# A change to a kernel

A Trainium2 kernel in raw Bass. Each change is traced through the code before it is run; then its result is given, and at the end why.

## The inputs

From the reference program:

~~~python
D_MODEL = 1024
BATCH = 1
SEQ = 512
DEPTH = 2
GRID_W = 64
CTX_LEN = 256
D_MIX = D_MODEL
HEAD_DIM = 64
POOL_GROUPS = 4
POOL_WINDOWS = (2, 4, 8, 16)
POOL_DIM = D_MIX // 4
POOL_GROUP_DIM = POOL_DIM // POOL_GROUPS
NA_HEADS = (D_MIX - POOL_DIM) // 2 // HEAD_DIM
NA_DIM = NA_HEADS * HEAD_DIM
NA_KH = 8
NA_KW = 16
RET_HEADS = (D_MIX - POOL_DIM - NA_DIM) // HEAD_DIM
RET_DIM = RET_HEADS * HEAD_DIM
RET_CHUNK = 128
D_FF = 2816
CONV_W = 3
ROPE_BASE = 10000.0
ROT_QUARTER = HEAD_DIM // 4
EPS = 1e-6
NEG_INF = -1e30
IN_SIZES = (POOL_DIM, NA_DIM, NA_DIM, NA_DIM, RET_DIM, RET_DIM, RET_DIM, RET_DIM)
IN_DIM = sum(IN_SIZES)
SPLIT_POINTS = tuple(int(s) for s in np.cumsum(IN_SIZES)[:-1])
DEPTH_2 = 1
MEM_TOKENS = 256
MLA_HEADS = 8
MLA_NOPE = 64
MLA_ROPE = 32
MLA_V = 64
MLA_Q_RANK = 256
MLA_KV_RANK = 128
Q_BLOCK = 128
HY_WIDTH = D_MODEL - MLA_HEADS * MLA_V
HY_ORDER = 2
HY_DIRS = 2
HY_BANDS = 16
HY_EMB = 1 + 2 * HY_BANDS
HY_FFN = 64
HY_TARGET = 1e-2
OFF_Q = 0
def setup_inputs(seed=0):
    out = dict(first_inputs(seed))
    for name, value in second_inputs(seed + 1).items():
        if name != "x":
            out[name + "_2"] = value
    return out
def setup_inputs(seed=0):
    import zlib
    import numpy as np
    out = dict(_drawn_inputs(seed))
    spreads = {}
    factors = {'norm1_g': 3.088,
     'na_rpb': 8.0,
     'ret_gn_g': 7.065,
     'norm2_g': 2.959,
     'conv_b': 2.903,
     'q_norm_g_2': 3.444,
     'hy_freq_2': 5.769,
     'attn_out_g_2': 3.779,
     'hy_out_g_2': 3.539,
     'cross_norm_g_2': 8.0,
     'mem_norm_g_2': 8.0,
     'ffn_norm_g_2': 2.827,
     'b_route_group_2': 23.953,
     'b_route_expert_2': 14.23,
     'final_norm_g_2': 7.795}
    for name, (base, spread) in spreads.items():
        noise = np.random.default_rng([zlib.crc32(name.encode()), seed]).standard_normal(out[name].shape)
        drawn = base * np.exp(spread * noise) if base else spread * noise
        out[name] = __import__('jax').numpy.asarray(drawn.astype(out[name].dtype))
    for name, factor in factors.items():
        out[name] = (out[name] * factor).astype(out[name].dtype)
    return out
~~~

## The kernel

This version passes the check below. Parts that the changes do not touch are left out, as marked.

~~~python
import contextlib
import dataclasses
import math
import numpy as np
import concourse.bass as bass
from concourse import mybir
from concourse.alu_op_type import AluOpType as ALU
F32 = mybir.dt.float32
F32R = mybir.dt.float32r
ACT = mybir.ActivationFunctionType
AX = mybir.AxisListType.X
P = 128
D = 1024
KT = D // P
S = 512
CTX = 256
T = S + CTX
DEPTH = 2
# ... lines 19 to 21 left out
HEAD = 64
# ... lines 23 to 39 left out
MOD_CONTEXT, MOD_SECOND = 24, 32
# ... lines 41 to 43 left out
POOL, NAQ, NAK, RQ, RK, GATE, NAV, RV, NPX = 0, 2, 5, 8, 11, 14, 17, 20, 23
MIXED = (0, 1, 2, 3, 4, 8, 9, 10)
MQ, MKV, MKR, HY = 0, 2, 3, 4
def strip_plan():
# ... lines 48 to 51 left out
    modulation = [(("w_mod", l), r(D), r(c, c + 256)) for l in range(DEPTH) for c in range(0, 6 * D, 256)]
# ... lines 53 to 86 left out
        self.at, self.n = {}, 0
    def add(self, name, count):
        self.at[name] = self.n
# ... lines 90 to 103 left out
def pack_vectors(x):
# ... lines 105 to 126 left out
    bias = np.concatenate([x["b_route_group_2"][0], x["b_route_expert_2"][0]])
# ... lines 128 to 130 left out
def constants():
# ... lines 132 to 158 left out
    for q in range(64, 96):
        first = q < 80
# ... lines 161 to 188 left out
    group = np.zeros((P, P))
# ... lines 190 to 242 left out
        self.sem = nc.alloc_semaphore(name)
        self.base = self.n = 0
    def up(self, by=1):
        self.n += by
        return self.sem
    def at(self, k):
        return self.base + k
# ... lines 250 to 260 left out
        self.partitions, self.width, self.first = partitions, width, first
# ... lines 262 to 265 left out
        self.first = 0 if need_ctx else CTX
# ... lines 267 to 275 left out
        for a, z, to, s in self.segments:
# ... lines 277 to 281 left out
        for a, z, to, s in self.segments:
# ... lines 283 to 332 left out
        self.done, self.ready, self.sined = b.sig("features_done"), b.sig("reduced"), b.sig("sined")
# ... lines 334 to 436 left out
class MemoryNorm:
    offset = 0
    def __init__(self, b, rooms, memory, squares, rstd, token_rstd):
        self.b, self.rooms, self.memory, self.squares, self.rstd, self.token_rstd = b, rooms, memory, squares, rstd, token_rstd
        self.areas = [b.bank(7, 256), b.bank(6)]
        self.token_area = b.bank(7)[:, 256:258]
    def of(self, k):
# ... lines 444 to 463 left out
    def on_scalar(self, act):
        b = self.b
        act.wait_ge(b.sig("summed").sem, b.sig("summed").at(1))
        for root, area in ((self.rstd[0], self.areas[0]), (self.token_rstd, self.token_area), (self.rstd[1], self.areas[1])):
            act.activation(root, area, ACT.Sqrt, scale=1.0 / D, bias=EPS).then_inc(b.sig("rooted").up(), 1)
# ... lines 469 to 473 left out
def tiles_in(width, *areas):
    return [a[:, i * width:(i + 1) * width] for a in areas for i in range(a.shape[1] // width)]
# ... lines 476 to 480 left out
class ModulationProducts:
    def __init__(self, b, first, count, bank, partial, resident=None):
        self.b, self.first, self.count, self.partial, self.resident = b, first, count, partial, resident
# ... lines 484 to 487 left out
    def products(self, pe, n):
        b = self.b
        if self.resident:
            area, landed = self.resident[n]
            pe.wait_ge(landed, 16)
# ... lines 493 to 502 left out
        mm.then_inc(b.done.up(), 1)
# ... lines 504 to 508 left out
    def copy(self, act, n):
        act.wait_ge(self.b.done.sem, self.ends[n])
# ... lines 511 to 519 left out
    def finish(self, dve):
        b, vstep = self.b, self.b.sig("vector_step")
        dve.wait_ge(self.summed.sem, self.summed.at(self.count))
        ps = self.sums_ps[:, 0:4 * self.count].rearrange("p (m s) -> p m s", s=2)
# ... lines 524 to 534 left out
class Builder:
    def __init__(self, nc, t, out):
# ... lines 537 to 539 left out
        def alloc(name, cols, twin=False):
            at = (nc.sbuf_base + 31) // 32 * 32
            area = nc.alloc_sbuf_tensor(name, [P, cols], F32)[:, :]
# ... lines 543 to 548 left out
        self.big = alloc("big", 17664, twin=True)
# ... lines 550 to 555 left out
        self.small = alloc("small", 128)
        self.work = alloc("work", 10872, twin=True)
        self.ps = nc.alloc_psum_tensor("ps", [P, 4096], F32)[:, :]
        self.ident = self.base[:, 0:P]
        self.ones = self.base[:, P:2 * P]
        self.group = self.base[:, 2 * P:3 * P]
        self.freq_w = self.base[:, 3 * P:3 * P + 2]
        self.rank = self.base[:, 3 * P + 2:3 * P + 10]
        self.earlier = self.base[:, 3 * P + 10:4 * P + 10]
# ... lines 565 to 570 stand in the diff
        self.cond_kept = self.small[:, 104:120].rearrange("p (k s) -> p k s", k=KT)
        self.x = self.h[:, :, 0:S]
        self.issued = 0
        self.ahead = self.turn = 0
        self.freed_at = []
        self.ramp, self.ramp_landed = self.work[:, 9728:10370], nc.alloc_semaphore("ramp_landed")
        self.hyena_landed = nc.alloc_semaphore("hyena_landed")
# ... lines 578 to 593 stand in the diff
    def bank(self, b, width=512, rows=P, first=0):
        return self.ps[first:first + rows, b * 512:b * 512 + width]
    def load_strips(self, sp, most=RING):
        until = min(len(self.freed_at) + most, STRIPS)
        for i in range(self.issued, until):
            if i >= RING:
                sp.wait_ge(self.done.sem, self.freed_at[i - RING])
            slot = i % RING
            sp.dma_start(self.ring[:, slot * STRIP:slot * STRIP + WIDTH[i]],
                         self.t["stream"][i, :, 0:WIDTH[i]]).then_inc(self.landed[slot], 16)
        self.issued = until
    def strip(self, pe, i):
        pe.wait_ge(self.landed[i % RING], 16 * (i // RING + 1))
# ... lines 607 to 619 left out
        self.ahead = count
# ... lines 621 to 640 left out
    def load(self, items):
        landed = self.sig("inputs_landed")
        with self.stage() as block:
            @block.scalar
            def _(act):
                for dst, src in items:
                    act.dma_start(dst, src).then_inc(landed.up(16), 16)
                act.wait_ge(landed.sem, landed.now())
        done, taken = self.done, self.sig("taken_by_vector")
    def project(self, units, strips, finish, sources, banks_each=1, prefetch=None, deferred=None, add=None, gpsimd=None,
                early=None, following_strip=False, loads=None, following_halves=False, after=None, beside=None, tiles_ahead=0):
        first = len(self.freed_at)
        done, taken = self.done, self.sig("taken_by_vector")
# ... lines 654 to 656 left out
        ahead, self.ahead = self.ahead, 0
        last_unit = {s: i for i, u in enumerate(units) for s in u.need}
        ends, evicted = [], []
# ... lines 660 to 688 left out
        with self.stage() as block:
            @block.tensor
            def _(pe):
                seen_strips, seen_tiles = 0, 0
                for i, u in enumerate(units):
# ... lines 694 to 701 left out
                    for j, tile in enumerate(u.tiles):
                        mine = j * len(u.need) // terms
                        if u.need[mine] >= seen_strips:
                            seen_strips += 1
                            if seen_strips > ahead:
                                pe.wait_ge(strip_low.sem, strip_low.at(seen_strips - ahead))
# ... lines 708 to 717 left out
                        if j == terms - 1 or (j + 1) * len(u.need) // terms != mine:
                            mm.then_inc(done.up(), 1)
# ... lines 720 to 732 left out
            def _(dve):
                def take(i):
                    if not units[i].carry:
                        dve.wait_ge(done.sem, ends[i])
# ... lines 737 to 741 left out
                def split_strip(s):
                    n, i = WIDTH[first + s], first + s
                    dve.wait_ge(strip_high.sem, strip_high.at(s + 1 - ahead))
# ... lines 745 to 757 left out
            def _(act):
                def split_strip(s):
                    if s >= 2:
                        act.wait_ge(done.sem, self.freed_at[first + s - 2])
# ... lines 762 to 770 left out
                def take(i):
                    if add:
                        if not units[i].carry:
                            act.wait_ge(taken.sem, taken.at(evicted[i]))
# ... lines 775 to 778 left out
        self.ahead = int(following_strip)
    def attention(self, heads, nq, width, depth, q, k, v, outs, scale, tmp, modulation=None, prefetch=None, ahead=0, normed_pairs=None, paired=None,
# ... lines 781 to 787 left out
        units = heads * nq
        span = 2 * nq if paired else nq
        group = 2 if paired else 1
        pbuf = [tmp[:, i * width:(i + 1) * width] for i in range(4)]
# ... lines 792 to 811 left out
        with self.stage() as block:
            @block.tensor
            def _(pe):
# ... lines 815 to 832 left out
                def values(g):
                    members = range(g * group, (g + 1) * group)
                    pe.wait_ge(copied.sem, copied.at((g + 1) * group))
# ... lines 836 to 871 left out
            def _(dve):
                def top(u):
                    b = u % 4
                    dve.wait_ge(scored.sem, scored.at(u + 1))
                    settle(dve, dve.reduce_max(stat[:, 0, b:b + 1], spsum[b], AX), vstep)
                    dve.tensor_scalar(stat[:, 1, b:b + 1], stat[:, 0, b:b + 1], -scale, None, ALU.mult).then_inc(tk.up(), 1)
                def normalise(u):
                    b = u % 4
                    dve.wait_ge(exped.sem, exped.at(u + 1))
                    settle(dve, dve.reciprocal(stat[:, 3, b:b + 1], stat[:, 2, b:b + 1]), vstep)
                    dve.tensor_scalar(pbuf[b], pbuf[b], stat[:, 3, b:b + 1], None, ALU.mult).then_inc(normed.up(), 1)
                def store(s):
                    dve.wait_ge(valued.sem, valued.at((s + 1) * span // group))
                    if paired:
                        dve.tensor_copy(paired.tile(s), opsum[s % len(opsum)][:, 0:nq * P]).then_inc(stored.up(), 1)
                        return
                    for n in range(n_out):
# ... lines 889 to 896 stand in the diff
                        store(u // span - 1)
                    if u - 1 in piece_at:
# ... lines 899 to 906 left out
                if modulation:
                    modulation.finish(dve)
            @block.scalar
            def _(act):
# ... lines 911 to 917 left out
                def copy(u):
                    act.wait_ge(turned.sem, turned.at(u + 1))
                    if u >= 4:
                        act.wait_ge(valued.sem, valued.at((u - 4) // group + 1))
# ... lines 922 to 929 left out
                for u in range(units):
# ... lines 931 to 937 left out
                    if u in piece_at:
                        n, value, high = strip_pieces[piece_at[u]]
                        act.wait_ge(self.landed[n % RING], 16 * (n // RING + 1))
# ... lines 941 to 952 left out
    def start(self):
        landed, done = self.sig("inputs_landed"), self.sig("conditioned")
        zeroed = self.sig("zeroed")
        self.first_modulation = [(self.big[:, i * STRIP:(i + 1) * STRIP], self.nc.alloc_semaphore(f"first_modulation_landed_{i}")) for i in range(MOD_FIRST)]
        with self.stage() as block:
            @block.sync
            def _(sp):
# ... lines 960 to 964 left out
                sp.dma_start(self.small[:, 48:48 + 4 * EDGE], self.t["edges"]).then_inc(self.edges_landed, 16)
            @block.scalar
            def _(act):
                for dst, src in ((self.vec, self.t["vectors"]), (self.base, self.t["base"])):
                    act.dma_start(dst, src).then_inc(landed.up(16), 16)
                act.wait_ge(landed.sem, landed.now())
                act.wait_ge(zeroed.sem, zeroed.at(1))
                act.activation(self.cond_kept, self.v("c", 0, 16).rearrange("p (k s) -> p k s", s=2), ACT.Silu)
                act.activation(self.cond[:, :, 0:2], self.v("c", 0, 16).rearrange("p (k s) -> p k s", s=2), ACT.Silu).then_inc(done.up(), 1)
                act.wait_ge(done.sem, done.now())
            @block.vector
            def _(dve):
                dve.memset(self.cond, 0.0).then_inc(zeroed.up(), 1)
    def modulation(self):
        work = ModulationProducts(self, 0, MOD_FIRST, self.bank(0), tiles_in(256, self.work[:, 0:512]), self.first_modulation)
# ... lines 980 to 996 left out
    def input_projection(self, l, need_ctx):
        px = self.big[:, 0:NPX * T].rearrange("p (n t) -> p n t", n=NPX)
        self.px = px
        w = self.work
        rooms = list(zip(tiles_in(T + 2, w[:, 0:KT * (T + 2)]), tiles_in(T + 2, self.xn)))
        deferred = Deferred(self, l, 0, True, w[:, 6160:9232], w[:, 9232:10000], rooms)
        whole = [need_ctx or NAK <= m < RQ or RK <= m < GATE or NAV <= m for m in range(NPX)]
        units = [Unit([m // 2], halves(m), range(KT), P, T + 2 if whole[m] else S + 2, first=0 if whole[m] else CTX) for m in range(NPX)]
        bias = self.small[:, 0:2 * NPX].rearrange("p (m s) -> p m s", s=2)
        def finish(dve, m, ps):
            x, rstd = CTX if whole[m] else 0, deferred.rstd
            dve.tensor_copy(bias[:, m, :], ps[:, x + S:x + S + 2])
            if whole[m]:
                dve.tensor_tensor(px[:, m, S:T], ps[:, 0:CTX], rstd[:, S:T], ALU.mult)
            if NAQ <= m < RQ or NAV <= m < RV:
# ... lines 1012 to 1031 stand in the diff
        runs = [(0, S, EDGE), (S, T, EDGE + S + EDGE)] if need_ctx else [(0, S, EDGE)]
        width = runs[-1][2] + runs[-1][1] - runs[-1][0] + EDGE
        settle(pool, pool.memset(padded[:, 0:width], 0.0), step)
        for a, b, o in runs:
            settle(pool, pool.tensor_copy(padded[:, o:o + b - a], px[:, n, a:b]), step)
        lo, hi = 1, width
        settle(pool, pool.tensor_tensor(sums[0][:, 1:width], padded[:, 0:width - 1], padded[:, 1:width], ALU.add), step)
        for level in range(2 + 2 * n):
# ... lines 1040 to 1044 left out
            group = level - 2 * n
# ... lines 1046 to 1051 left out
        for a, b, _ in runs:
            settle(pool, pool.tensor_tensor(px[:, n, a:b], padded[:, a:b], px[:, n, a:b], ALU.subtract), step)
    def neighbourhood(self, l, need_ctx):
        px = self.px
        w = self.work
        self.rope_table = self.high[1][:, 0:1024]
        values_of = self.xn[:, 0:15 * 384].rearrange("p (n c) -> p n c", n=15)
        self.va, self.vr = values_of[:, 0:9, :], values_of[:, 9:15, :]
        va = self.va
# ... lines 1061 to 1071 stand in the diff
        turned, copied, valued, stored = self.sig("turned"), self.sig("turned_copied"), self.sig("valued"), self.sig("stored")
        vstep, zeroed = self.sig("vector_step"), self.sig("zeroed")
        units, ahead = 12, 4
        bias_in = [self.sig(f"bias_landed_{i}") for i in range(ahead)]
        pbuf = [a.rearrange("p (e k) -> p e k", e=2) for a in tiles_in(1024, w[:, 0:3072], self.high[0][:, 0:1024])]
# ... lines 1077 to 1092 stand in the diff
                def scores(u):
                    p, i = divmod(u, 4)
# ... lines 1095 to 1097 left out
                    for out, first in ((slice(0, 256), a), (slice(256, 512), S)):
                        for e in range(2):
                            mm = pe.matmul(sps[u % 2][e][:, out], px[half[e], NAQ + p, i * P:(i + 1) * P], px[half[e], NAK + p, first:first + 256],
# ... lines 1101 to 1110 left out
                def values(u):
                    p, i = divmod(u, 4)
                    pe.wait_ge(copied.sem, copied.at(2 * u + 2))
                    if i == 0 and p >= len(yps):
                        pe.wait_ge(stored.sem, stored.at(p - len(yps) + 1))
                    for t, v in enumerate(local[i] + [va[:, 7], va[:, 8]]):
                        for e in range(2):
                            h = 2 * p + e
                            mm = pe.matmul(yps[p % len(yps)][half[e], i * P:(i + 1) * P], v[:, h * 64:(h + 1) * 64], pt[:, u % 2, e, t, :],
                                           start=i == 0 and t == 0, stop=i == 3 and t == 3)
# ... lines 1121 to 1126 stand in the diff
                        part = turning[n % 4][:, p * P:(p + 1) * P]
                        if tile == NAV:
                            mm = pe.transpose(part, px[:, tile + p, a:a + P], self.ident)
                        else:
                            mm = pe.matmul(part, px[:, tile + p, a:a + P], centring, start=True, stop=True)
                    mm.then_inc(values_turned.up(), 1)
                def mix_pool(n):
                    pe.wait_ge(tk.sem, tk.at(2 * (units - 1 + n)))
# ... lines 1135 to 1148 stand in the diff
                for u in range(units):
                    if u + 3 < units:
                        scores(u + 3)
                    if u >= units - 2:
                        mix_pool(u - units + 2)
                    for n in share[u][0:2]:
                        modulation.products(pe, n)
                    turn(u)
                    for n in share[u][2:]:
                        modulation.products(pe, n)
                    if u >= 1:
                        values(u - 1)
                if modulation:
                    modulation.sum(pe, modulation.count - 1)
# ... lines 1163 to 1182 stand in the diff
                        pool.tensor_scalar(pbuf[u % 4][:, e, :], pbuf[u % 4][:, e, :], stat[:, u % 4, 2, e:e + 1], None, ALU.mult).then_inc(normed.up(), 1)
            @block.vector
# ... lines 1185 to 1195 stand in the diff
                        dve.reduce_max(stat[:, u % 4, 0, e:e + 1], pbuf[u % 4][:, e, :], AX, negate=True).then_inc(tk.up(), 1)
                def invert(u):
                    dve.wait_ge(exped.sem, exped.at(2 * u + 2))
                    dve.reciprocal(stat[:, u % 4, 2, :], stat[:, u % 4, 1, :]).then_inc(inverted.up(), 1)
                def store(p):
                    dve.wait_ge(valued.sem, valued.at(4 * p + 4))
                    dve.tensor_copy(px[:, NAQ + p, 0:S].rearrange("p (r h c) -> p h r c", r=8, h=8),
                                    yps[p % len(yps)].rearrange("p (h r c) -> p h r c", h=8, r=8)).then_inc(stored.up(), 1)
                def rotate(step):
                    i, part = divmod(step, 3)
                    tile, swapped = px[:, RQ + i, 0:S], px[:, NAV + i, 0:S]
                    if part == 0:
                        dve.tensor_tensor(swapped, swapped, sin, ALU.mult).then_inc(rotated.up(), 1)
                    elif part == 1:
                        dve.tensor_tensor(tile, tile, cos, ALU.mult).then_inc(rotated.up(), 1)
# ... lines 1211 to 1227 stand in the diff
                        for step in range((u - 2) * 18 // (units - 2), (u - 1) * 18 // (units - 2)):
                            rotate(step)
                    if u % 4 == 1 and u >= 4:
                        store(u // 4 - 1)
# ... lines 1232 to 1238 stand in the diff
            @block.scalar
            def _(act):
                def exponentials(u):
                    for e in range(2):
                        act.wait_ge(tk.sem, tk.at(2 * u + e + 1))
# ... lines 1244 to 1250 stand in the diff
                    for e in range(2):
                        act.wait_ge(turned.sem, turned.at(2 * u + e + 1))
                        act.activation(pt[:, u % 2, e], tps[e].rearrange("p (t q) -> p t q", t=4), ACT.Copy).then_inc(copied.up(), 1)
                def copy_values(n):
# ... lines 1255 to 1261 stand in the diff
                    for n in share[u][0:2]:
                        modulation.copy(act, n)
                    copies(u)
                    if u + 3 < units:
                        exponentials(u + 3)
                    for n in share[u][2:]:
                        modulation.copy(act, n)
    def context_attention(self):
        px, va = self.px, self.va
        def rows(h):
            return slice(64 * (h % 2), 64 * (h % 2) + 64)
        self.attention(
# ... lines 1274 to 1279 left out
            modulation=ModulationProducts(self, MOD_CONTEXT, MOD_SECOND - MOD_CONTEXT, self.bank(5), tiles_in(256, self.work[:, 9216:9728])),
# ... lines 1281 to 1283 left out
    def retention(self, l, need_ctx):
        px, vr = self.px, self.vr
        w = self.work
        at = [0]
# ... lines 1288 to 1298 left out
        at[0] = 1560
# ... lines 1300 to 1308 left out
        landed, vstep = self.sig("inputs_landed"), self.sig("vector_step")
# ... lines 1310 to 1318 left out
        tps = [self.bank(6, 384), self.bank(7, 384)]
        sps = [self.bank(6), self.bank(7)]
        cps = [self.bank(4)[:, CTX:2 * CTX], self.bank(5, CTX)]
        yps = [self.bank(0), self.bank(1)]
# ... lines 1323 to 1326 left out
        with self.stage() as block:
# ... lines 1328 to 1409 left out
            def _(act):
                act.wait_ge(self.ramp_landed, 16 * (l + 1))
                for d, name in enumerate(("decay_f", "decay_b")):
                    act.activation(kd[:, d, :], self.v((name, l), 0, HEADS), ACT.Exp, scale=kramp[d]).then_inc(powered.up(), 1)
                for d, name in enumerate(("decay_pf", "decay_pb")):
                    act.activation(cd[:, d, :], self.v((name, l), 0, 3), ACT.Exp, scale=float(P)).then_inc(powered.up(), 1)
# ... lines 1416 to 1462 left out
            def _(dve):
# ... lines 1464 to 1492 left out
                ready = [2, 2, 4, 6, 6]
# ... lines 1494 to 1517 left out
                def normalise(p):
                    t = px[:, RQ + p, 0:qw]
                    dve.wait_ge(vstep.sem, vstep.at(p + 1))
                    dve.wait_ge(rooted.sem, rooted.at(p + 1))
                    dve.tensor_tensor(t, t, rstd[p % 2][:, 0:qw], ALU.mult).then_inc(gated.up(), 1)
# ... lines 1523 to 1536 left out
        units = [Unit([m // 2], halves(m), range(KT), P, width) for m in range(KT)]
        next_high, after = self.sig("next_high"), None
# ... lines 1539 to 1553 left out
        self.project(units, 4, finish, banks_each=2, prefetch=prefetch, add=add, gpsimd=gpsimd, after=after,
                     following_strip=bool(next_sources), following_halves=bool(next_sources), tiles_ahead=tiles_ahead,
                     sources=[(src(k)[:, 0:width], room) for k, room in zip(range(KT), rooms or tiles_in(width, self.work))])
# ... lines 1557 to 1565 left out
    def ffn_up(self, l, need_ctx, deferred):
# ... lines 1567 to 1570 left out
        ahead, self.ahead = self.ahead, 0
# ... lines 1572 to 1576 left out
        bias = self.small[:, 0:8].rearrange("p (b c s) -> p b c s", b=2, c=2)
        runs = [(0, S, 1, CTX, 0)] + ([(S, T, S + 2, 0, 1)] if need_ctx else [])
        done, evicted, shifted, convolved = self.sig("product_done"), self.sig("scaled"), self.sig("shifted"), self.sig("convolved")
        silued, zeroed, vstep, gated = self.sig("silued"), self.sig("zeroed"), self.sig("vector_step"), self.sig("gated")
# ... lines 1581 to 1585 left out
        first = len(self.freed_at)
# ... lines 1587 to 1600 left out
        with self.stage() as block:
            @block.gpsimd
            def _(pool):
                pool.memset(w[:, 0:4 * 772], 0.0).then_inc(zeroed.up(), 1)
            @block.tensor
            def _(pe):
                for i, c in halves_of:
# ... lines 1608 to 1611 left out
                    if i >= 2:
                        pe.wait_ge(evicted.sem, evicted.at(2 * (i - 2) + c + 1))
# ... lines 1614 to 1622 left out
                    mm.then_inc(done.up(), 1)
# ... lines 1624 to 1629 left out
            def _(act):
                def high(i, c):
                    self.strip(act, first + i)
                    act.wait_ge(done.sem, done.at(2 * (i - 1) + c + 1))
                    act.activation(high_w[c], half(i, c)[0], ACT.Copy).then_inc(strip_high.up(), 1)
                def shift(i, c):
                    act.wait_ge(evicted.sem, evicted.at(2 * i + c + 1))
                    for a, b, o, at, s in runs:
                        ins = act.activation(u[:, i % 2, c, o:o + b - a], u[:, i % 2, c, o:o + b - a], ACT.Identity, bias=bias[:, i % 2, c, s:s + 1])
                    ins.then_inc(shifted.up(), 1)
# ... lines 1640 to 1660 left out
            def _(dve):
                def low(i, c):
                    dve.wait_ge(strip_high.sem, strip_high.at(2 * (i - 1) + c + 1))
                    value, low_part = half(i, c)
                    dve.tensor_tensor(low_part, value, high_w[c].bitcast(F32), ALU.subtract).then_inc(strip_low.up(), 1)
                def evict(i, c):
                    ps = products[i % 2][c]
                    dve.wait_ge(done.sem, done.at(2 * i + c + 1))
# ... lines 1669 to 1671 left out
                    ins.then_inc(evicted.up(), 1)
                def convolve(i, c):
                    t = i + c * FT
                    uu, cc = u[:, i % 2, c, :], cv[:, i % 2, c, 0:n]
                    dve.wait_ge(shifted.sem, shifted.at(2 * i + c + 1))
# ... lines 1677 to 1692 left out
                dve.wait_ge(zeroed.sem, zeroed.at(1))
# ... lines 1694 to 1710 left out
    def down_sources(self, l, width):
        if l < DEPTH - 1:
            rooms, ahead = tiles_in(width, self.xn, self.work), 0
        else:
            at = (FT + 1) * width
            rooms = tiles_in(width, self.big[:, at:16384], self.xn, self.big[:, FT * width:at])
            ahead = (16384 - at) // width
        return [(self.g[:, k, :], room) for k, room in zip(range(FT), rooms)], ahead
    def ffn_down(self, l, need_ctx):
        width = T if need_ctx else S
        g, segments = self.g, self.gates(l, 5, need_ctx)
        units = [Unit([2 * m, 2 * m + 1], lambda w, j: w[j // 11].rearrange("p (k c) -> p k c", k=FT // 2)[:, j % 11, :], range(FT), P, width)
                 for m in range(KT)]
        def finish(eng, i, ps):
            for a, b, gate in segments:
                ins = eng.scalar_tensor_tensor(out=self.h[:, i, a:b], in0=ps[:, a:b], scalar=gate(i), in1=self.h[:, i, a:b],
                                               op0=ALU.mult, op1=ALU.add)
            return ins
        last = l == DEPTH - 1
        sources, tiles_ahead = self.down_sources(l, width)
        self.project(units, 2 * KT, finish, banks_each=2, sources=sources, tiles_ahead=tiles_ahead,
# ... lines 1732 to 1739 stand in the diff
        up_sources = self.ffn_sources(l, need_ctx)
        self.output_projection(lambda k: self.px[:, MIXED[k], :], self.gates(l, 2, need_ctx), lambda m: self.h[:, m, :], next_sources=up_sources)
        self.ffn_up(l, need_ctx, up_sources)
        self.ffn_down(l, need_ctx)
    def bigs(self, col, n, width):
        return self.big[:, col:col + n * width].rearrange("p (n t) -> p n t", n=n)
    def xns(self, n, width, col=0):
        return self.xn[:, col:col + n * width].rearrange("p (n t) -> p n t", n=n)
    def sine(self, eng, arg, k, vstep):
# ... lines 1749 to 1755 left out
        top = float(np.nextafter(np.float32(math.pi), np.float32(0)))
# ... lines 1757 to 1762 left out
    def hyena_filters(self):
# ... lines 1764 to 1772 left out
        done, vstep = self.sig("product_done"), self.sig("vector_step")
# ... lines 1774 to 1776 left out
        units = [(o, t, d) for o in range(2) for t in range(4) for d in range(2)]
        column = lambda o, d: slice((2 * o + d) * S, (2 * o + d + 1) * S)
        with self.stage() as block:
            @block.tensor
            def _(pe):
                for u, (o, t, d) in enumerate(units):
                    if u >= 8:
                        pe.wait_ge(multiplied.sem, multiplied.at(u - 7))
                    pe.matmul(self.bank(u % 8), h[0:65, t * P:(t + 1) * P], filt[0:65, column(o, d)], start=True, stop=True).then_inc(done.up(), 1)
# ... lines 1786 to 1804 left out
            def _(dve):
                def multiply(o):
                    for u in range(8 * o, 8 * o + 8):
                        _, t, d = units[u]
                        dve.wait_ge(done.sem, done.at(u + 1))
# ... lines 1810 to 1820 left out
                def take(o):
                    sp = spectra[:, o]
                    for m in range(2):
# ... lines 1824 to 1834 left out
                        dve.tensor_tensor(sp[:, 5 + 2 * m, :], odd[m][1], even_s, ALU.subtract).then_inc(taken.up(), 1)
# ... lines 1836 to 1848 left out
            def _(act):
                for u, (o, t, d) in enumerate(units):
                    if u >= 2:
                        act.wait_ge(multiplied.sem, multiplied.at(u - 1))
                    act.activation(ex[u % 2], decay[:, column(o, d)], ACT.Exp, scale=minus_time[:, t:t + 1]).then_inc(exped.up(), 1)
# ... lines 1854 to 1868 left out
        units = []
# ... lines 1870 to 1890 left out
        self.project(units, 8, finish, sources=norm.rooms, deferred=norm, tiles_ahead=PAIRED_AHEAD, add=add, after=after)
    def convolve_centre(self, act, i, out):
        src, weight, bias = self.p2[:, HY + i, :], self.v("hy_cw", 12 + i), self.v("hy_cb", i)
# ... lines 1894 to 1896 left out
        src, before, after = self.p2[:, HY + i, :], self.v("hy_cw", i), self.v("hy_cw", 24 + i)
# ... lines 1898 to 1910 left out
    def hyena(self):
# ... lines 1912 to 1916 left out
        done, vstep, conv, turned = self.sig("product_done"), self.sig("vector_step"), self.sig("convolved"), self.sig("turned")
# ... lines 1918 to 2090 left out
    def latent_queries_and_keys(self, q, kk, v):
# ... lines 2092 to 2095 left out
        first, self.ahead = len(self.freed_at), 0
# ... lines 2097 to 2101 left out
        units = [(kind, h) for h in range(MLA_HEADS) for kind in "qk"] + [("v", t) for t in range(4)]
        dst = {"q": lambda h: q[r, h, :], "k": lambda h: kk[0:64, h, :], "v": lambda t: v[:, t, :]}
        turned_tiles = [p2[r, MKR, :]] + [q[r, h, :] for h in range(MLA_HEADS)]
        done, copied, exchanged = self.done, self.sig("copied"), self.sig("rows_exchanged")
# ... lines 2106 to 2191 left out
        self.memory, self.memory_landed = self.bigs(0, KT, 256), self.nc.alloc_semaphore("memory_landed")
# ... lines 2193 to 2196 left out
        units = [Unit([m // 4], half_strip(m), range(4), P, S, carry=True) for m in range(KT)]
# ... lines 2198 to 2228 left out
        self.project(units, 4, finish, sources=rooms, deferred=OutputNorm(self, rooms, w[:, 7168:7680]), add=square, gpsimd=add_squares,
                     following_strip=True, after=after, tiles_ahead=4)
# ... lines 2231 to 2235 left out
    def memory_attention(self):
# ... lines 2237 to 2239 left out
        units, dst = [], []
# ... lines 2241 to 2255 left out
        self.project(units, 12, finish, sources=norm.rooms, deferred=norm, early=KT, tiles_ahead=KT)
# ... lines 2257 to 2270 left out
        squared, added, landed = self.sig("squared"), self.sig("squares_added"), self.sig("inputs_landed")
# ... lines 2272 to 2287 left out
    def route(self):
# ... lines 2289 to 2291 left out
        at = [0]
# ... lines 2293 to 2302 left out
        top, total, v1, v2, p1, p2, m, rstd = (take(4) for _ in range(8))
# ... lines 2304 to 2312 left out
        done, vstep, exped, ready = self.sig("product_done"), self.sig("vector_step"), self.sig("exponentials"), self.sig("argued")
# ... lines 2314 to 2485 left out
    def finish(self):
# ... lines 2487 to 2492 left out
        vstep, ready, stored, paired = self.sig("vector_step"), self.sig("normalised"), self.sig("outputs_stored"), self.sig("rows_added")
# ... lines 2494 to 2496 left out
        with self.stage() as block:
# ... lines 2498 to 2514 left out
            def _(dve):
# ... lines 2516 to 2521 left out
                def normalise(t):
                    dve.wait_ge(rooted.sem, rooted.at(t + 1))
                    settle(dve, dve.reciprocal(rs[:, t:t + 1], rs[:, t:t + 1]), vstep)
                    dve.scalar_tensor_tensor(out=y[:, t, :], in0=y[:, t, :], scalar=rs[:, t:t + 1], in1=self.last_gain,
                                             op0=ALU.mult, op1=ALU.mult).then_inc(ready.up(), 1)
# ... lines 2527 to 2563 left out
class DenseExperts:
    turns = EXPERTS // 2
    def __init__(self, b):
        self.b, nc = b, b.nc
        self.xn = b.xns(KT, S)
        big = b.big
# ... lines 2570 to 2574 left out
        self.gu_landed = [nc.alloc_semaphore(f"dense_gate_up_landed_{i}") for i in range(2)]
# ... lines 2576 to 2593 left out
        for landed in self.b.sparse.gu_landed[0:5] + self.b.sparse.gu_rest_landed[0:5] + self.b.sparse.dn_landed[0:6]:
# ... lines 2595 to 2613 left out
        pe.matmul(b.bank(7), b.ones, b.squares, start=True, stop=True).then_inc(self.summed, 1)
# ... lines 2615 to 2645 left out
        act.activation(self.rstd, self.b.bank(7), ACT.Sqrt, scale=1.0 / D, bias=EPS).then_inc(self.rooted, 1)
# ... lines 2647 to 2684 left out
        for t, landed in enumerate(self.b.sparse.shares_landed):
            pool.memset(self.b.big[:, 8192 + 2 * t * D:8192 + 2 * (t + 1) * D], 0.0).then_inc(landed, 16)
        pool.wait_ge(self.cleared, 2)
class SparseExperts:
    pairs = EXPERTS // 2
    def __init__(self, b):
        self.b, nc = b, b.nc
        big, ring, xn, w = b.big, b.ring, b.xn, b.work
# ... lines 2693 to 2702 left out
        self.gu_landed = [nc.alloc_semaphore(f"gate_up_landed_{i}") for i in range(6)]
        self.gu_rest_landed = [nc.alloc_semaphore(f"gate_up_rest_landed_{i}") for i in range(6)]
# ... lines 2705 to 2707 left out
        self.stored = [nc.alloc_semaphore(f"rows_stored_{i}") for i in range(2)]
# ... lines 2709 to 2713 left out
    def load_half_gu(self, sp, e, half):
        landed = (self.gu_landed, self.gu_rest_landed)[half][e % 6]
# ... lines 2716 to 2747 left out
    def tensor(self, pe):
# ... lines 2749 to 2755 left out
        for n in range(self.pairs):
            slots, landed = [(2 * n + e) % 6 for e in range(2)], 16 * (n // 3 + 1)
# ... lines 2758 to 2830 left out
        for t, landed in enumerate(self.shares_landed):
# ... lines 2832 to 2853 left out
~~~

## The check

Each version is built for the chip and then run in the instruction-level simulator with its race detector on. The run must end, and the outputs must be finite and agree with the reference within bounds. A version can fail by a data race, a semaphore race, a deadlock, NaN or inf, wrong values, a read of memory that it has not written, or a refusal by the build. The simulator fills memory that was never written with NaN and refuses most reads of bytes that still belong to an earlier tile.

## Change 1, to the kernel above

~~~diff
--- before.py
+++ after.py
@@ -565,6 +565,7 @@
         self.first_slot = self.base[:, 4 * P + 10:4 * P + 42]
         self.token_number = self.base[:, 4 * P + 42:4 * P + 46]
         self.sum_groups = self.base[:, 4 * P + 46:4 * P + 48]
+        self.bias_rooms = self.work[:, 5120:9216].rearrange("p (u e k) -> p u e k", u=4, e=2)
         self.window_edges = self.small[:, 48:48 + 4 * EDGE].rearrange("p (n e c) -> p n e c", n=2, e=2)
         self.edges_landed = nc.alloc_semaphore("window_edges_landed")
         self.cond = self.work[:, 10616:10872].rearrange("p (k s) -> p k s", k=KT)
@@ -578,16 +579,26 @@
         self.swap_landed = nc.alloc_semaphore("swapped_tiles_landed")
         self.landed = [nc.alloc_semaphore(f"strip_landed_{i}") for i in range(RING)]
         self.done = self.sig("product_done")
+        self.joined = None
     def sig(self, name):
         if name not in self.signals:
             self.signals[name] = Signal(self.nc, name)
         return self.signals[name]
     @contextlib.contextmanager
     def stage(self):
-        with self.nc.Block(no_gpsimd_drain=True) as block:
-            yield block
+        if self.joined:
+            yield self.joined
+        else:
+            with self.nc.Block(no_gpsimd_drain=True) as block:
+                yield block
         for s in self.signals.values():
             s.close()
+    @contextlib.contextmanager
+    def without_border(self):
+        with self.nc.Block(no_gpsimd_drain=True) as block:
+            self.joined = block
+            yield
+            self.joined = None
     def v(self, name, i=0, n=1):
         a = VEC[name] + i
         return self.vec[:, a:a + n]
@@ -889,8 +900,10 @@
                         dve.tensor_copy(outs(s)[n], opsum[(s * n_out + n) % len(opsum)][:, 0:nq * P]).then_inc(stored.up(), 1)
                 for u in range(3):
                     top(u)
+                normalise(0)
                 for u in range(units):
-                    normalise(u)
+                    if u + 1 < units:
+                        normalise(u + 1)
                     if u + 3 < units:
                         top(u + 3)
                     if u % span == 1 and u >= span:
@@ -1012,20 +1025,30 @@
                 eights = lambda a: a.rearrange("p (r h c) -> p r h c", r=8, h=8)
                 return dve.tensor_tensor(by_columns(px[:, m, 0:S]), eights(ps[:, x:x + S]), eights(rstd[:, 0:S]), ALU.mult)
             return dve.tensor_tensor(px[:, m, 0:S], ps[:, x:x + S], rstd[:, 0:S], ALU.mult)
-        shifted = self.sig("pool_tiles_shifted")
+        shifted, zeroed = self.sig("tile_shifted"), self.sig("zeroed")
         def add(act, m):
             function = ACT.Silu if GATE <= m < NAV else ACT.Identity
             for a, z, s in [(0, S, 0)] + ([(S, T, 1)] if whole[m] else []):
                 ins = act.activation(px[:, m, a:z], px[:, m, a:z], function, bias=bias[:, m, s:s + 1])
-            if m < NAQ:
-                ins.then_inc(shifted.up(), 1)
+            ins.then_inc(shifted.up(), 1)
+            if m == NAV:
+                act.activation(self.small[:, 47:48], self.ident[:, 0:1], ACT.Exp)
+                act.wait_ge(zeroed.sem, zeroed.at(1))
+                for u in range(2):
+                    self.load_bias(act, l, u)
         def pool_windows(pool):
             pool.wait_ge(self.sig("summed").sem, self.sig("summed").at(1))
             pool.wait_ge(self.edges_landed, 16)
             for n in range(2):
                 pool.wait_ge(shifted.sem, shifted.at(n + 1))
                 self.windows(pool, n, tiles_in(EDGE + S + EDGE + CTX + EDGE, w[:, 6160:6160 + 3 * 792]), need_ctx)
+            if not need_ctx:
+                pool.memset(px[:, RQ:RK, S:T], 0.0)
+            pool.memset(self.bias_rooms[:, 2:4, :, 256:512], 0.0).then_inc(zeroed.up(), 1)
         self.project(units, 12, finish, banks_each=2, sources=rooms, deferred=deferred, add=add, gpsimd=pool_windows)
+    def load_bias(self, queue, l, u):
+        landed = self.sig(f"bias_landed_{u % 4}")
+        queue.dma_start(self.bias_rooms[:, (u + 2) % 4, :, 0:256], self.t["bias"][12 * l + u].rearrange("p (e k) -> p e k", e=2)).then_inc(landed.up(16), 16)
     def windows(self, pool, n, areas, need_ctx):
         px, step = self.px, self.sig("pool_step")
         padded, sums = areas[0], areas[1:]
@@ -1061,11 +1084,11 @@
         value_tiles = [(NAV, 64 * h) for h in range(7)] + [(NAV, S), (NAV, S + P)] + [(RV, c * P) for c in range(6)]
         centring, centred = self.xn[:, 5760:5888], self.sig("centred")
         values_turned, values_copied, table_landed = self.sig("values_turned"), self.sig("values_copied"), self.sig("table_landed")
-        turning = [self.bank(4 + n, 384) for n in range(4)]
+        turning = [self.bank(2 + n, 384) for n in range(4)]
         pool_runs = [(0, S), (S, T)] if need_ctx else [(0, S)]
-        pool_mixed = self.sig("pool_mixed")
+        pool_mixed, pooled = self.sig("pool_mixed"), [self.ps[:, 3072:4096], self.ps[:, 0:1024]]
         first, end = (MOD_FIRST, MOD_CONTEXT) if l == 0 else (MOD_SECOND, MOD_STRIPS)
-        modulation = ModulationProducts(self, first, end - first, self.bank(7), tiles_in(256, w[:, 9216:9728]))
+        modulation = ModulationProducts(self, first, end - first, self.bank(5), tiles_in(256, w[:, 9216:9728]))
         conditioned = self.sig("conditioned")
         scored, tk = self.sig("scored"), self.sig("max_taken")
         exped, inverted, normed = self.sig("exponentials"), self.sig("sums_inverted"), self.sig("normalised")
@@ -1077,16 +1100,15 @@
         cos, sin = self.rope_table[:, 0:S], self.rope_table[:, S:2 * S]
         rotated = self.sig("rotated")
         pt = w[:, 3072:5120].rearrange("p (u e t q) -> p u e t q", u=2, e=2, t=4)
-        gt = w[:, 5120:9216].rearrange("p (u e k) -> p u e k", u=ahead, e=2)
+        gt = self.bias_rooms
         stat = self.small[:, 0:24].rearrange("p (u a e) -> p u a e", u=4, a=3)
         half = [slice(0, 64), slice(64, 128)]
-        sps = [[self.bank(2 * i + e) for e in range(2)] for i in range(2)]
-        tps = [self.bank(4 + e) for e in range(2)]
-        yps = [self.bank(6 + i) for i in range(1 if modulation else 2)]
+        projected, evicted, shifted = self.done, self.sig("taken_by_vector"), self.sig("tile_shifted")
+        sps = [[self.bank(first + e) for e in range(2)] for first in (6, 0)]
+        tps = [self.bank(2 + e) for e in range(2)]
+        yps = [self.bank(4)]
         local = [[va[:, first], va[:, first + 2]] for first in WINDOW]
         share = [range(u * modulation.count // units, (u + 1) * modulation.count // units) if modulation else () for u in range(units)]
-        def load_bias(queue, u):
-            queue.dma_start(gt[:, u % ahead, :, 0:256], self.t["bias"][12 * l + u].rearrange("p (e k) -> p e k", e=2)).then_inc(bias_in[u % ahead].up(16), 16)
         with self.stage() as block:
             @block.tensor
             def _(pe):
@@ -1121,6 +1143,10 @@
                     mm.then_inc(valued.up(), 1)
                 def turn_values(n):
                     tile, a = value_tiles[n]
+                    if n in (0, 9):
+                        pe.wait_ge(shifted.sem, shifted.at(tile + 3 - NPX))
+                    if n in (0, 2):
+                        pe.wait_ge(evicted.sem, evicted.at(n // 2 - 1))
                     if n >= 4:
                         pe.wait_ge(values_copied.sem, values_copied.at(n - 3))
                     for p in range(3):
@@ -1135,14 +1161,19 @@
                     for side in range(2):
                         r = half[side]
                         for a, b in pool_runs:
-                            mm = pe.matmul(self.ps[r, n * 1024 + a:n * 1024 + b], self.v(("pool_w", l), 64 * n, 64)[r, :], px[r, n, a:b], start=True, stop=True)
+                            mm = pe.matmul(pooled[n][r, a:b], self.v(("pool_w", l), 64 * n, 64)[r, :], px[r, n, a:b], start=True, stop=True)
                     mm.then_inc(pool_mixed.up(), 1)
+                pe.wait_ge(shifted.sem, shifted.at(GATE - NPX))
+                pe.wait_ge(evicted.sem, evicted.at(-3))
                 scores(0)
+                pe.wait_ge(evicted.sem, evicted.at(-2))
                 scores(1)
-                pe.wait_ge(centred.sem, centred.at(1))
-                for n in range(15):
+                for n in range(9):
                     turn_values(n)
                 scores(2)
+                pe.wait_ge(centred.sem, centred.at(1))
+                for n in range(9, 15):
+                    turn_values(n)
                 pe.wait_ge(values_copied.sem, values_copied.at(15))
                 if l > 0:
                     pe.wait_ge(conditioned.sem, conditioned.at(1))
@@ -1163,20 +1194,23 @@
                 values(units - 1)
             @block.sync
             def _(sp):
-                for u in range(ahead):
-                    load_bias(sp, u)
+                sp.wait_ge(projected.sem, projected.at(0))
+                sp.wait_ge(zeroed.sem, zeroed.at(0))
+                for u in range(2, ahead):
+                    self.load_bias(sp, l, u)
                 sp.dma_start(self.rope_table, self.t["rope"]).then_inc(table_landed.up(16), 16)
                 sp.wait_ge(table_landed.sem, table_landed.now())
                 sp.wait_ge(values_turned.sem, values_turned.at(15))
                 for b in range(8):
                     to, of = slice(16 * b, 16 * b + 16), slice(16 * (b ^ 1), 16 * (b ^ 1) + 16)
-                    sp.dma_start(px[to, NAV:NAV + 6, 0:S], px[of, RQ:RQ + 6, 0:S]).then_inc(self.swap_landed, 16)
+                    sp.dma_start(self.big[to, NAV * T:(NAV + 6) * T], self.big[of, RQ * T:(RQ + 6) * T]).then_inc(self.swap_landed, 16)
                 if l == DEPTH - 1:
                     self.load_ramp(sp)
                 self.load_strips(sp)
             @block.gpsimd
             def _(pool):
-                pool.memset(gt[:, :, :, 256:512], 0.0).then_inc(zeroed.up(), 1)
+                pool.wait_ge(projected.sem, projected.at(0))
+                pool.memset(gt[:, 0:2, :, 256:512], 0.0).then_inc(zeroed.up(), 1)
                 for u in range(units):
                     pool.wait_ge(inverted.sem, inverted.at(u + 1))
                     for e in range(2):
@@ -1185,11 +1219,11 @@
             def _(dve):
                 def top(u):
                     dve.wait_ge(scored.sem, scored.at(u + 1))
-                    dve.wait_ge(bias_in[u % ahead].sem, bias_in[u % ahead].at(16 * (u // ahead + 1)))
+                    dve.wait_ge(bias_in[u % ahead].sem, bias_in[u % ahead].at(16 * (u // ahead + (u % ahead >= 2))))
                     if u >= 4:
                         dve.wait_ge(turned.sem, turned.at(2 * (u - 3)))
                     for e in range(2):
-                        dve.scalar_tensor_tensor(out=pbuf[u % 4][:, e, :], in0=sps[u % 2][e], scalar=HEAD ** -0.5, in1=gt[:, u % ahead, e, :],
+                        dve.scalar_tensor_tensor(out=pbuf[u % 4][:, e, :], in0=sps[u % 2][e], scalar=HEAD ** -0.5, in1=gt[:, (u + 2) % ahead, e, :],
                                                  op0=ALU.mult, op1=ALU.add).then_inc(vstep.up(), 1)
                     for e in range(2):
                         dve.wait_ge(vstep.sem, vstep.now() - 1 + e)
@@ -1211,17 +1245,18 @@
                     else:
                         dve.wait_ge(rotated.sem, rotated.at(2 * i + 2))
                         dve.tensor_tensor(tile, tile, swapped, ALU.add)
+                dve.wait_ge(zeroed.sem, zeroed.at(0))
+                for u in range(2):
+                    top(u)
+                dve.tensor_tensor(centring, self.ident, self.group, ALU.subtract).then_inc(centred.up(), 1)
                 if l > 0:
                     settle(dve, dve.memset(self.cond, 0.0), vstep)
                     dve.tensor_copy(self.cond[:, :, 0:2], self.cond_kept).then_inc(conditioned.up(), 1)
-                dve.tensor_tensor(centring, self.ident, self.group, ALU.subtract).then_inc(centred.up(), 1)
                 dve.wait_ge(zeroed.sem, zeroed.at(1))
-                for u in range(3):
-                    top(u)
                 for u in range(units):
                     invert(u)
-                    if u + 3 < units:
-                        top(u + 3)
+                    for ready in range(2 if u == 0 else u + 3, min(u + 4, units)):
+                        top(ready)
                     if u == 2:
                         dve.wait_ge(self.swap_landed, 8 * 16 * (l + 1))
                     if u >= 2:
@@ -1232,7 +1267,7 @@
                 for n in range(2):
                     dve.wait_ge(pool_mixed.sem, pool_mixed.at(n + 1))
                     for a, b in pool_runs:
-                        dve.tensor_scalar(px[:, n, a:b], self.ps[:, n * 1024 + a:n * 1024 + b], self.v(("pool_scale", l), n), None, ALU.mult)
+                        dve.tensor_scalar(px[:, n, a:b], pooled[n][:, a:b], self.v(("pool_scale", l), n), None, ALU.mult)
                 store(2)
                 if modulation:
                     modulation.finish(dve)
@@ -1244,7 +1279,7 @@
                         act.activation(pbuf[u % 4][:, e, :], pbuf[u % 4][:, e, :], ACT.Exp, bias=stat[:, u % 4, 0, e:e + 1],
                                        accum_out=stat[:, u % 4, 1, e:e + 1]).then_inc(exped.up(), 1)
                     if u + ahead < units:
-                        load_bias(act, u + ahead)
+                        self.load_bias(act, l, u + ahead)
                 def copies(u):
                     if u >= 2:
                         act.wait_ge(valued.sem, valued.at(u - 1))
@@ -1255,7 +1290,7 @@
                     act.wait_ge(values_turned.sem, values_turned.at(n + 1))
                     act.activation(values_of[:, n, :], turning[n % 4], ACT.Copy).then_inc(values_copied.up(), 1)
                 for u in range(3):
-                    for n in range((0, 5, 10)[u], (5, 10, 15)[u]):
+                    for n in range((0, 5, 9)[u], (5, 9, 15)[u]):
                         copy_values(n)
                     exponentials(u)
                 for u in range(units):
@@ -1732,8 +1767,9 @@
                      following_strip=True, loads=self.load_hyena_inputs if last else None, beside=FilterFeatures(self) if last else None)
     def layer(self, l):
         need_ctx = l < DEPTH - 1
-        self.input_projection(l, need_ctx)
-        self.neighbourhood(l, need_ctx)
+        with self.without_border():
+            self.input_projection(l, need_ctx)
+            self.neighbourhood(l, need_ctx)
         if need_ctx:
             self.context_attention()
         self.retention(l, need_ctx)
~~~

### Trace

1. Inventory of the diff, in order.
 - `bias_rooms` views work 5120:9216 as four rooms of 1024.
 - `stage()` reuses `self.joined`, and `without_border` opens one Block over `input_projection` and `neighbourhood`.
 - `attention`: DVE normalises one unit earlier.
 - `input_projection`: every unit increments `tile_shifted`. At m == NAV, ACT writes small 47, waits `zeroed` and loads bias 0 and 1. Pool zeroes px RQ S:T (l = 1) and the tails of rooms 2 and 3.
 - `neighbourhood`: `sps` moves to banks 6,7 / 0,1, `tps` to 2,3, `yps` to 4, `turning` to 2..5, modulation to 5, `pooled` to 6,7 / 0,1. New waits are added, the swap DMA is T wide, and the `top` order changes.

2. Signal arithmetic. `at(k)` is base + k, and the loop after each yield closes every signal. Later code reads `at(0)` as "all of the projection" and negatives as "all but the last few". The body of `close` is left out. The existing use of `at(1)` in successive stages under one name fits base = n. The joined Block still runs that loop after each half, so bases advance although the barrier is gone.

3. PSUM handover. Is any bank rewritten before eviction? Units are two banks wide. If four pairs rotate, unit 19 sits in 6,7, unit 20 in 0,1, unit 21 in 2,3 and unit 22 in 4,5; the bank rotation itself is left out. `scores(0)` (6,7) follows `evicted.at(-3)`, which is units 0..19. `scores(1)` (0,1) follows `at(-2)`, unit 20. `turn_values(0)` (bank 2) follows `at(-1)`, unit 21, which also covers n = 1 in bank 3. `turn_values(2)` (bank 4) follows `at(0)`, unit 22, covering n = 3. The four waits match that rotation exactly.

4. px reads by PE. Scores need NAQ and NAK tiles 2..7; `shifted.at(GATE - NPX)` = at(-9) means 14 units shifted. `turn_values(0)` waits at(17+3-23) = at(-3), 20 units, so NAV is ready. n = 9 waits at(0), so RV is ready. ACT is strict FIFO, so the count names the units.

5. `stat` is small 0:24 and overlaps `bias` columns of m = 0..11, which ACT reads in `add`. DVE first writes `stat` in `top(0)`, after `scored`, after 14 shifts. Units 12..22 use columns 24..45. That is why the wait reaches GATE. Column 47 lies outside both bias (0:46) and edges (48 on).

6. SBUF handover. `pbuf` covers w 0:3072 and high[0]; the projection's sources occupy w 0:6160. DVE writes `pbuf` only after `scored`, and MATMULs complete in program order as the Trainium skill's TensorE page states, so all projection reads are over. `values_of` is written by ACT after `values_turned`, and `centring` after `top(1)`. The rope load and rooms 0 and 1 (5120:7168) follow `projected.at(0)`, on SP and on Pool alike. Modulation partials 9216:9728 overlap rstd 9232:10000, but the products come after `evicted.at(0)`, as does `load_ramp`, through `values_turned.at(15)`.

7. Rooms 2 and 3 are 7168:9216. Window areas are 6160:8536 on Pool, finished by `settle` before the memset; the sums area 6160:9232 is released by `summed`. ACT loads bias 0 and 1 only after `zeroed.at(1)`. The inner use of Deferred's area is left out; the windows already reused most of it after the same wait.

8. Bias counts. u = 0: room 2, `bias_landed_0` base already includes 16, so at(0) is right. u = 2: room 0, at(16) from SP. u = 4: room 2, at(16), loaded by ACT after `exponentials(0)`, whose `tk` shows `top(0)` read room 2. u = 6: at(32). u = 11: 16*(2+1) = 48 for loads 3, 7 and 11 on semaphore 3, with nothing from the projection; correct. Each next load on a semaphore follows a consumed one, so no count mixes two transfers.

9. Tails of the rooms. `top(0)` and `top(1)` follow `zeroed.at(0)`; `top(2)` and `top(3)` read rooms 0 and 1 after `zeroed.at(1)`. The SP load of 0:256 and the memset of 256:512 are disjoint.

10. Deadlock at m == NAV? ACT blocks until Pool finishes; Pool needs `summed`, the edges, and `shifted` 1 and 2, all from earlier ACT work. No cycle. Start of the second half: ACT copies 0..4, exp 0, copies 5..8, exp 1, copies 9..14, exp 2. PE: scores 0 and 1, turns 0..8, scores 2, turns 9..14. Turn 8 needs copy 4; turn 9 needs copy 5. DVE: tops 0 and 1, `centring`, invert 0 (exp 0), tops 2 and 3. `scores(3)` follows `values_copied` 15, and those copies precede exp 2, so `top(3)` is served. Middle trip u = 5 does `top(8)`; u = 8 does `top(11)`; u = 9 gives range(12, 12), empty. Each unit is taken once.

11. Swap DMA. It now moves columns S:T too. Sources are RQ and RK tiles: at l = 1 RQ is not `whole`, so its S:T would hold no fresh data, but `pool.memset(px[:, RQ:RK, S:T], 0.0)` fills it and SP waits `zeroed.at(0)`. RK is whole. Destination NAV and RV S:T was already turned: `value_tiles` includes S, S + P and all six RV chunks, before `values_turned.at(15)`. Later attention takes `va`, and retention takes `vr`.

12. `mix_pool(0)` waits tk 22, meaning `top(10)` is done with banks 6,7; `mix_pool(1)` waits tk 24, `top(11)`, banks 0,1. `pooled` is ordered that way. The Pool results in px 0 and 1 reach PE through DVE's `zeroed.at(0)`. `turning`, `tps`, `yps` and modulation share banks 2..5 only after `values_copied.at(15)`.

13. `attention`: at u = 0 the order is normalise 1, top 3. `normalise(u+1)` needs exp u+1, whose top came earlier (tops through u+2 are done). The last trip skips it; every unit is normalised once. `store` waits for units already normalised. The ACT loop is partly left out, but normalising earlier asks only for an exponential whose top is past.

14. Weighing: no printed line gives a fault. The riskiest access is `scores(1)` into banks 0,1 while unit 21 or 22 may still be in eviction; `evicted.at(-2)` closes it under the four-pair rotation. What remains uncertain is the unseen bank rotation and the Block accepting two bodies per engine. The forecast is a pass.

Verdict before the run: it passes the check (chance of passing: 80 in 100).

### Result

The version passed the check. It also gave the right result on a Trainium2 chip.

## Why change 1 passed

A near version read memory that it had not written, or went out of bounds:

~~~text
RuntimeError: Attempt to read data for sbuf tensor big (id: 9) accessed memory that's potentially conflicting with
  - big_rounded_50 (line 545, 
~~~

From that version to this one:

~~~diff
--- before.py
+++ after.py
@@ -1043,4 +1043,6 @@
                 pool.wait_ge(shifted.sem, shifted.at(n + 1))
                 self.windows(pool, n, tiles_in(EDGE + S + EDGE + CTX + EDGE, w[:, 6160:6160 + 3 * 792]), need_ctx)
+            if not need_ctx:
+                pool.memset(px[:, RQ:RK, S:T], 0.0)
             pool.memset(self.bias_rooms[:, 2:4, :, 256:512], 0.0).then_inc(zeroed.up(), 1)
         self.project(units, 12, finish, banks_each=2, sources=rooms, deferred=deferred, add=add, gpsimd=pool_windows)
~~~

The easiest place to break was the widened swap, whose source became `self.big[of, RQ * T:(RQ + 6) * T]`. It reads all T = 768 columns of tiles 8 to 13.

At l = 1 `need_ctx` is false. `whole` then covers RK (11 to 13) but not RQ (8 to 10), so the projection writes only columns 0:512 of the RQ tiles. Columns 512:768 keep what an earlier phase left. The old swap took `0:S` only and never read them.

The near version differs only by lacking `pool.memset(px[:, RQ:RK, S:T], 0.0)`. Its message names `big` read over bytes still belonging to `big_rounded_50`, a name that fits the twin allocation of `big`. The message is cut off before the reading instruction. The kernel before the change passed without the memset, and the swap is the only read that the diff widens onto these bytes, so the swap DMA is the reader.

The memset writes those bytes through `big`. Pool then issues the memset that increments `zeroed`, and SP runs `sp.wait_ge(zeroed.sem, zeroed.at(0))` before the swap. Each Q7 core does its share in order and both operands cover the same partitions, so that increment covers both memsets.

The rule, that most reads of another tile's bytes are refused, comes from the check and the message. Printed rotation reads only `0:S` of the swapped tiles, so harm on a chip from the near version looks unlikely; that is not run.

The trace in hindsight. The forecast was right. Step 11 decided it: RQ is not `whole` at l = 1, the memset fills S:T, and SP waits for it.

Step 5 is false in "That is why the wait reaches GATE": the `stat` overlap ends at m = 11, so 12 shifts would do, and the scores need 8; the wait asks for 14. The ordering it claims still holds.

Step 10 is false in "all from earlier ACT work": `edges_landed` is raised by a DMA that SP issues in `start`, and the producer of `summed` is not printed. Only the `shifted` counts are shown to come from ACT. Its finding of no cycle held in the run.

The other counts recompute. Steps 3 and 14 rested on a left-out bank rotation, step 2 on a left-out `close`, and steps 7 and 13 partly on left-out lines. The pass settles that one Block accepts two bodies per engine and that these runs met no fault in the PSUM handover. Step 14 named `scores(1)` as riskiest, whereas the near run broke on the bytes of step 11. Under the rotation of step 3, `evicted.at(-2)` waits for unit 20, which holds banks 0,1; units 21 and 22 sit in banks 2 to 5 and are no risk to `scores(1)`.

To carry over. When a copy is widened from the columns in use to whole tiles, check for every layer variant that each added source column was last written under that tensor's name, and that the copy waits for the write.
